# A change to a kernel

A Trainium2 kernel in raw Bass. Each change is traced through the code before it is run; then its result is given, and at the end why.

## The inputs

From the reference program:

~~~python
D_MODEL = 1024
BATCH = 1
SEQ = 1024
DEPTH = 1
N_MIXERS = 4
EPS = 1e-6
LN_EPS = 1e-5
CHUNK = 128
D_FF = 4 * D_MODEL
GM_WIDTH = 2 * D_MODEL
GM_GROUPS = 8
GM_GDIM = GM_WIDTH // GM_GROUPS
S5_WIDTH = D_MODEL
S5_GROUP = 16
S5_GROUPS = S5_WIDTH // S5_GROUP
S5_STATE = 64
S5_DT_MIN = 1e-3
S5_DT_MAX = 1e-1
RET_HEADS = max(4, D_MODEL // 256)
RET_DK = D_MODEL // RET_HEADS
RET_DV = 2 * RET_DK
RET_QD = RET_HEADS * RET_DK
RET_VD = RET_HEADS * RET_DV
ROPE_BASE = 10000.0
SC_WIDTH = D_MODEL
CONV_WIDTH = 3
kernel_name = "interleaved_hybrid_gmlp_s5_retnet_shortconv"
~~~

The reference program's inputs, by name, type and shape:

~~~text
x: float32 [1, 1024, 1024]
norm1_g: float32 [1, 1024]
norm2_g: float32 [1, 1024]
mlp_w1: float32 [1, 1024, 4096]
mlp_w2: float32 [1, 4096, 1024]
final_g: float32 [1024]
a_w_in: float32 [1, 1024, 4096]
a_ln_g: float32 [1, 2048]
a_ws: float32 [1, 8, 128, 128]
a_bs: float32 [1, 8, 128]
a_w_out: float32 [1, 2048, 1024]
b_w_in: float32 [0, 1024, 1024]
b_log_dt: float32 [0, 64]
b_a_re: float32 [0, 64, 64]
b_a_im: float32 [0, 64, 64]
b_b_re: float32 [0, 64, 64, 16]
b_b_im: float32 [0, 64, 64, 16]
b_c_re: float32 [0, 64, 16, 64]
b_c_im: float32 [0, 64, 16, 64]
b_d: float32 [0, 1024]
b_w_glu: float32 [0, 1024, 2048]
c_w_in: float32 [0, 1024, 6144]
c_gn_g: float32 [0, 2048]
c_w_out: float32 [0, 2048, 1024]
d_w_in: float32 [0, 1024, 3072]
d_conv_w: float32 [0, 3, 1, 1024]
d_w_out: float32 [0, 1024, 1024]
~~~

## The kernel

This version passes the check below. Parts that the changes do not touch are left out, as marked.

~~~python
from contextlib import ExitStack
import concourse.bass as bass
from concourse import mybir
F32 = mybir.dt.float32
F32R = mybir.dt.float32r
ALU = mybir.AluOpType
ACT = mybir.ActivationFunctionType
P = 128
T = 1024
D = 1024
W = 2 * D
F = 4 * D
GROUPS = 8
NB = 512
# ... lines 15 to 18 left out
QT = NB // P
# ... lines 20 to 24 left out
SUMMED = [2, 3, 4, 5, 6, 7]
S_SINGLE = ["a11", "a12", "s2", "s1", "s3", "s4", "a22"]
S_DOUBLE = ["a11", "s1", "s2", "s4", "s3", "a12", "a22"]
COMBOS = ["a12", "s2", "s1", "s3", "s4", "a22"]
REGIONS = ["a11", "a12", "a22", "s2", "s3", "s4", "s1"]
BLOCKS = ["c11", "c22", "c12", "c21"]
# ... lines 31 to 34 left out
def slot(n, pos):
    return 7 * n + pos + (7 if n >= 4 else 0)
def slot_double(d, pos):
    return 28 + pos if d == 0 else 63 + 7 * (d - 1) + pos
def unit(n, pos, k):
    return 4 * (7 * n + pos) + k + (56 if n >= 4 else 0)
def unit_double(d, pos, k):
    return (112 if d == 0 else 280 + 56 * (d - 1)) + 8 * pos + k
# ... lines 43 to 48 left out
def acted_count(n, blk, m):
    i = BLOCKS.index(blk)
    return (12 * n if n < 4 else 48 + 16 * (n - 4)) + 4 * i + m + 1
def relu_count(n, blk, m):
    return 12 * (n - 4) + 4 * BLOCKS.index(blk) + m + 1
def block_piece(n, blk, m):
# ... lines 55 to 60 stand in the diff
def trunk(nc, x, norm1_g, norm2_g, mlp_w1, mlp_w2, final_g, a_w_in, a_ln_g, a_ws, a_bs, a_w_out, out):
    x_v = x.rearrange("a (m p) d -> p (a m) d", p=P)
    out_v = out.rearrange("a (m p) d -> p (a m) d", p=P)
    w_in_v = a_w_in.rearrange("a (k p) c -> p (a k) c", p=P)
    w_out_v = a_w_out.rearrange("a (e p) c -> p (a e) c", p=P)
# ... lines 66 to 68 left out
    with ExitStack() as ctx:
# ... lines 70 to 75 left out
        HALF = 8192
# ... lines 77 to 81 left out
        def region(name):
            return BASE + REGION * REGIONS.index(name)
        high = {s: at(f"{s}_high", [P, QT, NB], region(s), F32R) for s in REGIONS}
        low = {s: at(f"{s}_low", [P, QT, NB], region(s) + HALF, F32R) for s in REGIONS}
        raw_a11 = at("raw_a11", [P, QT, NB], region("s3"))
        raw_a21 = at("raw_a21", [P, QT, NB], region("s3") + HALF)
        raw_s3 = at("raw_s3", [P, QT, NB], region("s3") + HALF)
        raw_a12 = at("raw_a12", [P, QT, NB], region("s4"))
        raw_s2 = at("raw_s2", [P, QT, NB], region("s4") + HALF)
        raw_s4 = at("raw_s4", [P, QT, NB], region("s4") + HALF)
        raw_s1 = at("raw_s1", [P, QT, NB], region("s1") + HALF)
        raw_a22 = at("raw_a22", [P, QT, NB], region("a22") + HALF)
        raw_of = {"a12": raw_a12, "s2": raw_s2, "s1": raw_s1, "s3": raw_s3, "s4": raw_s4, "a22": raw_a22}
        junk_a = at("junk_a", [P, 4, D], region("s1"))
        junk_b = at("junk_b", [P, 4, D], region("s2"))
# ... lines 97 to 100 left out
        quarter = [view(q_at + HALF * i, QT) for i in range(4)]
        pair_b11 = view(region("s2"), 2 * QT)
        pair_b12 = view(region("s3"), 2 * QT)
        pair_b22 = view(region("s4"), 2 * QT)
        pair_t2 = view(region("s1"), 2 * QT)
        left3 = view(region("a22"), QT)
        rows = at("rows", [P, MT, D], r_at)
        block_of = {"c11": rows[:, 0:4, 0:NB], "c12": rows[:, 0:4, NB:], "c21": rows[:, 4:8, 0:NB],
                    "c22": rows[:, 4:8, NB:]}
# ... lines 110 to 152 left out
        ps = ctx.enter_context(nc.psum_tensor("banks", [P, BANKS, NB], F32))
# ... lines 154 to 189 left out
        sum_stored = {s: sem(f"sum_stored_{s}") for s in REGIONS}
# ... lines 191 to 195 left out
        low_done = sem("low_done")
        combo_high = sem("combo_high")
        combo_low = sem("combo_low")
        combo_sum = sem("combo_sum")
# ... lines 200 to 204 left out
        s_summed = sem("s_summed")
# ... lines 206 to 224 left out
        landed = {}
        def set_of(s):
            return range(4 * (s % 2), 4 * (s % 2) + 4)
# ... lines 228 to 231 left out
        def left_buffer(d, half):
            turn = half + (14 if d == 2 else 0)
# ... lines 234 to 249 left out
        Y_FINAL = {"c12": 3, "c22": 4, "c11": 5, "c21": 6}
        def filled(eng, what, bank):
            eng.wait_ge(full[bank], fill[what, bank] + 1)
        def emptied(eng, what, bank):
            eng.wait_ge(drained[bank], fill[what, bank] + 1)
# ... lines 255 to 263 left out
        def _(pe):
# ... lines 265 to 269 left out
            def products(bank, stat_high, stat_low, mov_high, mov_low, start, stop, begins):
# ... lines 271 to 275 left out
                last = nc.tensor.matmul(ps[:, bank, :], stat_low, mov_high, start=False, stop=stop,
                                        skip_group_check=True)
                if stop:
                    last.then_inc(full[bank], 1)
            def single_unit(n, pos, k):
# ... lines 281 to 286 left out
                pe.wait_ge(low_done, unit(n, pos, k) + 1)
# ... lines 288 to 300 left out
            def double_unit(d, pos, k):
                pe.wait_ge(low_done, unit_double(d, pos, k) + 1)
                e = (k + 2) % 4
                left, right = (0, 1) if left_first(d, pos, k) else (1, 0)
# ... lines 305 to 324 left out
            def turn(n, blk, banks):
# ... lines 326 to 339 left out
            def single(n):
                for pos in range(7):
# ... lines 342 to 350 left out
                    if pos == 3 and kind(n) == "u":
                        if n == 2:
                            for bank in other_set(0)[0:2]:
                                emptied(pe, "ws", bank)
                        mini(n, "c11")
                    for k in range(4):
                        single_unit(n, pos, k)
                        if n == 0 and pos == 0 and k < 3:
                            turn(0, ["a12", "a21", "a22"][k], set_of(1))
                        if n == 4 and pos == 0 and k == 1:
                            turn(4, "a22", set_of(slot(4, 1)))
                        if pos == 0 and k == 2 and n == 3:
                            mini(2, "c21")
                        if pos == 6 and k == 1 and kind(n) == "u":
                            mini(n, "c22")
                if kind(n) == "u":
                    mini(n, "c12")
            def double(d):
                for pos in range(7):
                    if d == 0 and pos == 5:
                        turn(4, "a11", set_of(slot_double(0, 5)))
                    for k in range(8):
# ... lines 373 to 375 left out
                        if d == 0 and pos == 6 and k == 2:
                            turn(4, "a21", set_of(slot_double(0, 5)))
                        if d == 0 and pos == 6 and k == 5:
                            turn(4, "a12", set_of(slot_double(0, 5)))
# ... lines 380 to 387 left out
            turn(0, "a11", set_of(1))
# ... lines 389 to 396 left out
        def _(sp):
            counts = {}
            def load(key, dst, src, signal, name):
                counts[name] = counts.get(name, 0) + 16
                landed[key] = (signal, counts[name])
                sp.dma_start(dst, src).then_inc(signal, 16)
            def load_weight(n, b):
                i = places(n)["b11" if b == "b21 again" else b]
                load((b, n), quarter[i][:, :, :], weight(n, b[0:3]), quarter_landed[i], f"quarter{i}")
# ... lines 406 to 411 left out
            def load_left(d, half):
                pos, h = half // 2, half % 2
                n = summed_of(d, h)
                s = S_DOUBLE[pos]
                b = left_buffer(d, half)
# ... lines 417 to 423 stand in the diff
                    old = half - 3
                    sp.wait_ge(low_done, unit_double(d, old // 2, 4 * (old % 2) + 3) + 1)
                elif d == 2:
                    old = half + 11
                    sp.wait_ge(low_done, unit_double(1, old // 2, 4 * (old % 2) + 3) + 1)
                elif half == 2:
                    n = 3 if d == 0 else 7
                    filled(sp, ("product", n, 6), set_of(slot(n, 6))[3])
                else:
                    n = 3 if d == 0 else 7
                    sp.wait_ge(low_done, unit(n, 4 + half, 3) + 1)
            def store_sum(n, s, src):
                sp.dma_start(sums_of(n, s), src).then_inc(sum_stored[s], 16)
            def block_ready(n, blk):
                if kind(n) == "u":
                    sp.wait_ge(gated, block_piece(n - 2, blk, 3))
                elif kind(n) == "v" and blk == "c21":
                    for bank in chain_set(n):
                        emptied(sp, ("product", n, 6), bank)
                else:
                    sp.wait_ge(acted, acted_count(n, blk, 3))
            def store_block(n, blk):
# ... lines 446 to 448 left out
                else:
                    store_sum(n, {"c11": "a11", "c22": "a22", "c12": "a12"}[blk], block_of[blk])
            def store_s(n, i):
                s, src = [("s3", spare[:, :, :]), ("s1", block_of["c21"]), ("s2", block_of["c22"]),
                          ("s4", block_of["c12"])][i]
                sp.wait_ge(s_summed, s_sum(n, i))
                store_sum(n, s, src)
# ... lines 456 to 462 left out
            def previous_rest(n):
                if n >= 0 and kind(n) == "u":
                    store_block(n, "c22")
# ... lines 466 to 468 left out
            def single(n):
                prev = n - 1 if n != 4 else -1
                previous_rest(prev)
                if prev in SUMMED:
                    store_s(prev, 0)
                if prev in SUMMED:
                    store_s(prev, 1)
                    store_s(prev, 2)
                if kind(n) == "u":
                    if prev in SUMMED:
                        sp.wait_ge(sum_stored["s3"], 16 * (SUMMED.index(prev) + 1))
                    load_v(n, "c11")
                if prev in SUMMED:
# ... lines 482 to 488 stand in the diff
                    load_v(n, "c12")
                sp.wait_ge(low_done, unit(n, 3, 3) + 1)
                load_weight(n, "b21 again")
                if n in (3, 7):
                    filled(sp, ("product", n, 2), set_of(slot(n, 2))[3])
# ... lines 494 to 496 left out
                if kind(n) == "u":
                    for bank in other_set(n):
                        filled(sp, ("mini", n, "c11"), bank)
                    load_v(n, "c22")
                    store_block(n, "c11")
                if n not in (3, 7):
                    sp.wait_ge(low_done, unit(n, 4, 3) + 1)
# ... lines 504 to 506 left out
                    sp.wait_ge(low_done, unit(n, 5, 3) + 1)
                    load_weight(n + 1, "b21")
                else:
# ... lines 510 to 512 left out
                    filled(sp, ("product", n, 4), set_of(slot(n, 4))[3])
# ... lines 514 to 516 left out
                if kind(n) != "u":
                    store_block(n, "c22")
                if n not in (3, 7):
                    sp.wait_ge(low_done, unit(n, 6, 3) + 1)
                    load_weight(n + 1, "b22")
                else:
                    filled(sp, ("product", n, 5), set_of(slot(n, 5))[3])
# ... lines 524 to 526 left out
                if kind(n) == "u":
                    for bank in other_set(n):
                        filled(sp, ("mini", n, "c22"), bank)
                    load_v(n, "c21")
            def load_rows(d, blk):
                load(("rows", d, blk), block_of[blk],
                     {"c11": x_v[:, 0:4, 0:NB], "c12": x_v[:, 0:4, NB:], "c21": x_v[:, 4:8, 0:NB],
                      "c22": x_v[:, 4:8, NB:]}[blk] if d == 0 else y_of(blk), rows_landed[blk], f"rows_{blk}")
            def double(d):
                def left(half):
                    left_freed(d, half)
                    load_left(d, half)
                if d < 2:
                    n = 3 if d == 0 else 7
                    last = 16 * (SUMMED.index(n) + 1)
                    previous_rest(n)
                    left(2)
                    store_s(n, 0)
                    sp.wait_ge(sum_stored["a11"], last)
# ... lines 546 to 556 stand in the diff
                else:
                    left(2)
                    left(3)
                if d == 0:
                    for bank in chain_set(3):
# ... lines 562 to 564 left out
                left(4)
                sp.wait_ge(low_done, unit_double(d, 1, 7) + 1)
                sp.wait_ge(t_summed, t_sum_double(d, 3))
                load_pair(d, "b21")
                for half in (5, 6):
                    left(half)
                if d == 0:
                    sp.wait_ge(t_summed, t_sum(3, 3))
                    load_weight(4, "b11")
                    sp.wait_ge(low_done, unit(3, 6, 3) + 1)
                    load_weight(4, "b21")
                for half in (7, 8):
                    left(half)
                if d == 1:
                    sp.wait_ge(low_done, unit_double(1, 3, 7) + 1)
                    sp.wait_ge(t_summed, t_sum_double(1, 5))
                    load_pair(2, "b22")
                for half in (9, 10):
                    left(half)
                if d == 1:
                    sp.wait_ge(low_done, unit_double(1, 4, 7) + 1)
# ... lines 586 to 589 left out
                for half in (11, 12):
                    left(half)
                if d == 1:
                    sp.wait_ge(low_done, unit_double(1, 5, 7) + 1)
# ... lines 594 to 596 left out
                left(13)
# ... lines 598 to 600 left out
                if d == 0:
                    y_final(sp, "c22")
                    sp.dma_start(y_of("c22"), block_of["c22"]).then_inc(y_stored["c22"], 16)
                    y_final(sp, "c11")
                    sp.dma_start(y_of("c11"), block_of["c11"]).then_inc(y_stored["c11"], 16)
                    sp.wait_ge(low_done, unit_double(0, 6, 3) + 1)
                    load_weight(4, "b12")
                    sp.wait_ge(low_done, unit_double(0, 6, 7) + 1)
# ... lines 609 to 634 left out
        def _(act):
# ... lines 636 to 639 left out
            def right_ready(n, pos):
                if pos in (0, 1, 5):
                    act.wait_ge(*landed[["b11", "b21", "", "", "", "b22"][pos], n])
                else:
                    act.wait_ge(t_summed, t_sum(n, {2: 1, 3: 0, 4: 2, 6: 3}[pos]))
            def right_place(n, pos):
                return quarter[places(n)[{0: "b11", 1: "b21", 2: "b21", 3: "b11", 4: "b12", 5: "b22", 6: "b21"}[pos]]]
            def split_high(n, pos, k):
                if pos == 7:
                    n, pos = n + 1, 0
                u = unit(n, pos, k)
                right_ready(n, pos)
                if n == 4 and pos == 0 and k < 2:
                    act.wait_ge(unit_begun, done(unit_double(0, 6, 6)))
                elif n == 4 and pos == 0:
                    filled(act, ("double", 0, 6), set_of(slot_double(0, 6))[3])
                elif u >= 4 and k < 3:
                    act.wait_ge(unit_begun, done(u - 4))
                elif u >= 4:
                    before = (n, pos - 1) if pos else (n - 1, 6)
                    filled(act, ("product", *before), set_of(slot(*before))[3])
                nc.scalar.activation(ring_high[k][:, :], right_place(n, pos)[:, k, :], ACT.Copy)\
                  .then_inc(high_done, 1)
            def split_pair_high(d, pos, k):
# ... lines 664 to 670 stand in the diff
                    act.wait_ge(t_summed, t_sum_double(d, {1: 0, 2: 2, 4: 4, 6: 6}[pos] + h))
                j = 8 * pos + k
                last = 3 if d == 0 else 7
                if d < 2 and j < 2:
                    filled(act, ("product", last, 1), set_of(slot(last, 1))[3])
                elif d < 2 and j == 2:
                    act.wait_ge(unit_begun, done(u - 5))
                elif d < 2 and j == 3:
                    filled(act, ("product", last, 6), set_of(slot(last, 6))[3])
                elif k != 3:
                    act.wait_ge(unit_begun, done(u - 4))
                else:
                    before = (d, pos - 1) if pos else (d - 1, 6)
                    filled(act, ("double", *before), set_of(slot_double(*before))[3])
                nc.scalar.activation(pair_high[(k + 2) % 4][:, :, :], pair_of(d, pos, k), ACT.Copy)\
                  .then_inc(high_done, 1)
            def next_high(n, k):
                if n in (3, 7):
                    split_pair_high(0 if n == 3 else 1, 0, k)
                else:
                    split_high(n, 7, k)
            def evict_turned(n, blk, banks):
                dst = {"a11": raw_a11, "a12": raw_a12, "a21": raw_a21, "a22": raw_a22}[blk]
                kb = int(blk[2]) - 1
                if n == 4 and blk in ("a11", "a12"):
                    act.wait_ge(low_done, unit_double(0, 4 if blk == "a11" else 3, 7) + 1)
                for k in range(4):
                    f = 4 * kb + k if n == 0 else 4 * (1 - kb) + k
                    gain = g1[:, f:f + 1] if n == 0 else g2[:, f:f + 1]
                    filled(act, ("turn", n, blk), banks[k])
                    nc.scalar.activation(dst[:, k, :], ps[:, banks[k], :], ACT.Copy, scale=gain)\
                      .then_inc(drained[banks[k]], 1)
            def high_a11(n, banks):
                for k in range(4):
                    emptied(act, ("turn", n, "a11"), banks[k])
                    nc.scalar.activation(high["a11"][:, k, :], raw_a11[:, k, :], ACT.Copy).then_inc(combo_high, 1)
            def high_combo(n, s):
                if s == "a12":
                    for bank in set_of(1 if n == 0 else slot_double(0, 5)):
                        emptied(act, ("turn", n, s), bank)
                    if n == 4:
                        act.wait_ge(unit_begun, done(unit_double(0, 6, 5)))
                elif s == "a22":
# ... lines 714 to 720 stand in the diff
                banks = set_of(slot(n, pos))
                if n in (1, 2):
                    act.wait_ge(v_stored[blk], 16 * n)
                    act.wait_ge(ln_counted, block_piece(n - 1, blk, 3))
                elif n == 4:
                    act.wait_ge(y_stored[blk], 16)
                elif n > 2:
                    act.wait_ge(s_summed, s_sum(n - 1, 0))
                    act.wait_ge(sum_stored[["a11", "s4", "s2"][i]], 16 * (SUMMED.index(n - 1) + 1))
# ... lines 730 to 733 left out
            def finished(n, blk, m):
                pos = {"c11": 1, "c22": 4, "c12": 5, "c21": 6}[blk]
                bank = set_of(slot(n, pos))[m]
# ... lines 737 to 739 left out
                emptied(act, ("product", n, pos), bank)
                return block_of[blk][:, m, :]
            def activate(n, blk):
                banks = chain_set(n)
                if blk == "c21":
                    if n == 1:
                        act.wait_ge(v_stored["c21"], 16)
                        act.wait_ge(ln_counted, block_piece(0, "c21", 3))
                    elif n == 4:
                        act.wait_ge(y_stored["c21"], 16)
                    elif kind(n) == "u":
# ... lines 751 to 757 stand in the diff
                        nc.scalar.activation(block_of[blk][:, m, :], src, ACT.Gelu_apprx_tanh)\
                          .then_inc(drained[banks[m]] if blk == "c21" else acted, 1)
                    return
                for m in range(4):
                    src = finished(n, blk, m)
                    nc.scalar.activation(block_of[blk][:, m, :], src, ACT.Relu)\
                      .then_inc(drained[banks[m]] if blk == "c21" else relued, 1)
                for m in range(4):
                    if blk == "c21":
                        emptied(act, ("product", n, 6), banks[m])
# ... lines 768 to 770 left out
            def normalise(n, blk):
                tb = int(blk[1]) - 1
                held = block_of["c21"] if blk == "c12" else spare
                act.wait_ge(*landed["v", n, blk])
# ... lines 775 to 779 left out
            def square_rows(d, blk, sums, signal):
                tb, fb = int(blk[1]) - 1, int(blk[2]) - 1
                pos = Y_FINAL[blk]
                if blk == "c12":
                    act.wait_ge(sum_stored["s3"], 32 if d == 0 else 16 * len(SUMMED))
                for m in range(4):
                    emptied(act, ("double", d, pos), set_of(slot_double(d, pos))[m])
                    nc.scalar.activation(spare[:, m, :], block_of[blk][:, m, :], ACT.Square,
                                         accum_out=sums[:, fb, 4 * tb + m:4 * tb + m + 1]).then_inc(signal, 1)
            def single(n):
                if n == 0:
                    evict_turned(0, "a12", set_of(1))
                    high_combo(0, "a12")
                    split_high(0, 1, 0)
                    evict_turned(0, "a21", set_of(1))
                    split_high(0, 1, 1)
                    evict_turned(0, "a22", set_of(1))
                    split_high(0, 1, 2)
                    split_high(0, 1, 3)
                elif n == 4:
                    high_combo(4, "a12")
                    split_high(4, 1, 0)
                    evict_turned(4, "a22", set_of(slot(4, 1)))
                    split_high(4, 1, 1)
                    square_rows(0, "c21", y_sq, y_squared)
                    split_high(4, 1, 2)
                    split_high(4, 1, 3)
                else:
                    activate(n - 1, "c21")
                    split_high(n, 1, 0)
                    if kind(n - 1) == "u":
# ... lines 811 to 819 stand in the diff
                split_high(n, 2, 3)
                if n == 2:
                    act.wait_ge(ln_step, MT + 1)
                    nc.scalar.activation(ln_std[:, :], ln_ve[:, :], ACT.Sqrt).then_inc(ln_rooted, 1)
                split_high(n, 3, 0)
                if n in (0, 4):
                    high_combo(n, "s1")
                if kind(n) == "u":
                    normalise(n, "c11")
                split_high(n, 3, 1)
                activate(n, "c11")
                split_high(n, 3, 2)
                split_high(n, 3, 3)
                split_high(n, 4, 0)
                if n in (0, 4):
                    high_combo(n, "s3")
                split_high(n, 4, 1)
                snap(n, 1)
# ... lines 838 to 850 stand in the diff
                    high_combo(n, "a22")
                if kind(n) == "u":
                    normalise(n, "c12")
                split_high(n, 6, 1)
                activate(n, "c22")
                split_high(n, 6, 2)
                split_high(n, 6, 3)
# ... lines 858 to 862 left out
            def double(d):
                for pos in range(7):
                    if pos == 0 and d < 2:
                        activate(3 if d == 0 else 7, "c21")
                    if pos == 5 and d == 0:
                        evict_turned(4, "a11", set_of(slot_double(0, 5)))
# ... lines 869 to 874 left out
                    if pos == 5 and d == 0:
                        high_a11(4, set_of(slot_double(0, 5)))
                    split_pair_high(d, pos, 6)
                    if pos == 5 and d != 1:
                        square_rows(d, "c22", y_sq if d == 0 else o_sq, y_squared if d == 0 else o_squared)
                    if pos == 6 and d == 0:
                        evict_turned(4, "a21", set_of(slot_double(0, 5)))
# ... lines 882 to 884 left out
                    if pos == 6 and d == 0:
                        evict_turned(4, "a12", set_of(slot_double(0, 5)))
                    for k in range(4):
                        if pos < 6 or d == 1:
                            split_pair_high(d, pos + 1, k)
                        elif d == 0:
                            split_high(3, 7, k)
# ... lines 892 to 905 left out
            split_high(0, 0, 0)
            emptied(act, "gains", 7)
# ... lines 908 to 910 left out
            split_high(0, 0, 1)
            square_x(5)
            root_x(4)
            split_high(0, 0, 2)
            square_x(6)
            root_x(5)
            split_high(0, 0, 3)
# ... lines 918 to 934 left out
        def _(dve):
            def mean_x(m):
                c = slice(m, m + 1)
                dve.wait_ge(x_squared, m + 1)
                nc.vector.tensor_scalar(x_ms[:, c], x_sq[:, c], 1.0 / D, EPS, ALU.mult, ALU.add)\
# ... lines 940 to 947 left out
            def right_place(n, pos):
                return quarter[places(n)[{0: "b11", 1: "b21", 2: "b21", 3: "b11", 4: "b12", 5: "b22", 6: "b21"}[pos]]]
            def split_low(n, pos, k):
                if pos == 7:
                    n, pos = n + 1, 0
                dve.wait_ge(high_done, unit(n, pos, k) + 1)
                nc.vector.tensor_tensor(ring_low[k][:, :], right_place(n, pos)[:, k, :],
                                        ring_high[k][:, :].bitcast(F32), ALU.subtract).then_inc(low_done, 1)
            def split_pair_low(d, pos, k):
                if pos == 7:
                    d, pos = d + 1, 0
                e = (k + 2) % 4
                dve.wait_ge(high_done, unit_double(d, pos, k) + 1)
                nc.vector.tensor_tensor(pair_low[e][:, :, :], pair_of(d, pos, k), pair_high[e][:, :, :].bitcast(F32),
                                        ALU.subtract).then_inc(low_done, 1)
            def next_low(n, k):
                if n in (3, 7):
                    split_pair_low(0 if n == 3 else 1, 0, k)
                else:
                    split_low(n, 7, k)
            def sum_t(n, i):
                q = {b: quarter[i][:, :, :] for b, i in places(n).items()}
                if i == 0:
                    dve.wait_ge(*landed["b12", n])
                    dve.wait_ge(low_done, unit(n, 0, 3) + 1)
                    args = q["b11"], q["b12"], q["b11"]
                elif i == 1:
                    dve.wait_ge(*landed["b22", n])
                    dve.wait_ge(t_summed, t_sum(n, 0))
                    dve.wait_ge(low_done, unit(n, 1, 3) + 1)
                    args = q["b21"], q["b22"], q["b11"]
                elif i == 2:
                    dve.wait_ge(t_summed, t_sum(n, 0))
                    args = q["b12"], q["b22"], q["b12"]
                else:
                    dve.wait_ge(*landed["b21 again", n])
                    dve.wait_ge(low_done, unit(n, 2, 3) + 1)
                    args = q["b21"], q["b11"], q["b21"]
                nc.vector.tensor_tensor(*args, ALU.subtract).then_inc(t_summed, 1)
            def sum_t_double(d, i, h):
                c = slice(4 * h, 4 * h + 4)
                if i == 0:
                    dve.wait_ge(*landed["b11", d, h])
                    dve.wait_ge(*landed["b12", d, h])
                    dve.wait_ge(low_done, unit_double(d, 0, 4 * h + 3) + 1)
                    args = pair_b11[:, c], pair_b12[:, c], pair_b11[:, c]
                elif i == 1:
                    dve.wait_ge(*landed["b22", d, h])
                    dve.wait_ge(t_summed, t_sum_double(d, h))
                    args = pair_t2[:, c], pair_b22[:, c], pair_b11[:, c]
                elif i == 2:
                    dve.wait_ge(t_summed, t_sum_double(d, h))
                    args = pair_b12[:, c], pair_b22[:, c], pair_b12[:, c]
                else:
                    dve.wait_ge(*landed["b21", d, h])
                    dve.wait_ge(low_done, unit_double(d, 2, 4 * h + 3) + 1)
                    args = pair_t2[:, c], pair_b11[:, c], pair_t2[:, c]
                nc.vector.tensor_tensor(*args, ALU.subtract).then_inc(t_summed, 1)
            def low_a11(n, k):
                dve.wait_ge(combo_high, (10 if n == 4 else 0) + k + 1)
                nc.vector.tensor_tensor(low["a11"][:, k, :], raw_a11[:, k, :], high["a11"][:, k, :].bitcast(F32),
                                        ALU.subtract).then_inc(combo_low, 1)
            def low_combo(n, s):
                dve.wait_ge(combo_high, combo_high_count(n, s))
# ... lines 1012 to 1030 stand in the diff
                pos = {"c11": 1, "c22": 4, "c12": 5}[blk]
                kept = {"c11": 0, "c22": 3, "c12": 2}[blk]
                for m in range(4):
                    bank = set_of(slot(n, pos))[m]
                    emptied(dve, ("product", n, kept), set_of(slot(n, kept))[m])
                    filled(dve, ("product", n, pos), bank)
                    nc.vector.tensor_tensor(block_of[blk][:, m, :], ps[:, bank, :], block_of[blk][:, m, :], ALU.add)\
                      .then_inc(drained[bank], 1)
            ADD_TO = ["c11", "c22", "c12", "c12", "c22", "c11", "c21"]
            def add_rows(d, pos):
                blk = ADD_TO[pos]
                tb = int(blk[1]) - 1
                before = {3: (d, 2), 4: (d, 1), 5: (d, 0)}.get(pos)
                if before is None and d < 2:
                    dve.wait_ge(*landed["rows", d, blk])
                elif before is None:
                    before = d - 1, Y_FINAL[blk]
                for m in range(4):
                    bank = set_of(slot_double(d, pos))[m]
                    filled(dve, ("double", d, pos), bank)
                    if before:
                        emptied(dve, ("double", *before), set_of(slot_double(*before))[m])
                    piece = block_of[blk][:, m, :]
                    if d == 0:
                        nc.vector.tensor_tensor(piece, ps[:, bank, :], piece, ALU.add).then_inc(drained[bank], 1)
                    else:
                        nc.vector.scalar_tensor_tensor(
                            out=piece, in0=ps[:, bank, :], scalar=y_r2[:, 4 * tb + m:4 * tb + m + 1], in1=piece,
                            op0=ALU.mult, op1=ALU.add).then_inc(drained[bank], 1)
            def count_v(n, blk):
                tb, fb = int(blk[1]) - 1, int(blk[2]) - 1
                for m in range(4):
                    if blk == "c21":
                        emptied(dve, ("product", n, 6), chain_set(n)[m])
# ... lines 1065 to 1068 left out
            def gate(n, blk, m):
# ... lines 1070 to 1077 left out
                nc.vector.scalar_tensor_tensor(
                    out=scratch[:, j % 2, :].rearrange("p (c t) -> p c t", t=P),
                    in0=ps[:, banks[m], :].rearrange("p (c t) -> p c t", t=P), scalar=ln_g[:, f:f + 1],
                    in1=bias[:, g:g + 1, :].to_broadcast([P, QT, P]), op0=ALU.mult, op1=ALU.add)\
                  .then_inc(drained[banks[m]], 1)
            def sum_s(n, i):
                last = SUMMED.index(n)
                c = block_of
                if i == 0:
                    if kind(n) == "u":
                        dve.wait_ge(gated, block_piece(n - 2, "c21", 3))
                    else:
                        dve.wait_ge(acted, acted_count(n, "c21", 3))
# ... lines 1091 to 1096 stand in the diff
                    dve.wait_ge(sum_stored["a22"], 16 * (last + 1))
                    dve.wait_ge(s_summed, s_sum(n, 0))
                    args = c["c22"], c["c22"], spare[:, :, :], ALU.subtract
                else:
                    dve.wait_ge(sum_stored["a12"], 16 * (last + 1))
                    dve.wait_ge(s_summed, s_sum(n, 2))
                    args = c["c12"], c["c12"], c["c22"], ALU.subtract
                nc.vector.tensor_tensor(*args).then_inc(s_summed, 1)
            def single(n):
                prev = n - 1 if n not in (0, 4) else -1
                summed = prev in SUMMED
                if n == 0:
                    low_combo(0, "a12")
# ... lines 1110 to 1116 stand in the diff
                elif n == 4:
                    add_rows(0, 6)
# ... lines 1119 to 1125 stand in the diff
                    split_low(4, 1, 3)
                else:
                    if kind(prev) == "u":
                        for m in range(4):
                            gate(prev, "c12", m)
                    split_low(n, 1, 0)
                    sum_t(n, 0)
                    split_low(n, 1, 1)
                    if kind(prev) == "u":
                        gate(prev, "c21", 0)
                        gate(prev, "c21", 1)
                    split_low(n, 1, 2)
                    if kind(prev) == "u":
                        gate(prev, "c21", 2)
                        gate(prev, "c21", 3)
                    split_low(n, 1, 3)
                sum_t(n, 1)
                split_low(n, 2, 0)
                if n in (0, 4):
                    low_combo(n, "s2")
# ... lines 1146 to 1151 stand in the diff
                if summed:
                    sum_s(prev, 2)
                split_low(n, 2, 3)
                if n in (1, 2):
                    count_v(prev, "c21")
                if n == 2:
# ... lines 1158 to 1162 left out
                    nc.vector.tensor_scalar(ln_ve[:, :], ln_mv[:, :, 1], LN_EPS, None, ALU.add).then_inc(ln_step, 1)
# ... lines 1164 to 1169 left out
                split_low(n, 3, 0)
                if n in (0, 4):
                    low_combo(n, "s1")
                split_low(n, 3, 1)
                if summed:
                    sum_s(prev, 3)
                split_low(n, 3, 2)
                sum_t(n, 2)
                split_low(n, 3, 3)
# ... lines 1179 to 1182 left out
                        nc.vector.tensor_copy(ws_t[:, 4 * i:4 * i + 4, :],
                                              ps[:, bank, :].rearrange("p (g s) -> p g s", s=P))\
                          .then_inc(drained[bank], 1)
                if n == 2:
                    dve.wait_ge(bias_landed, 16)
# ... lines 1188 to 1211 stand in the diff
                if n in (0, 4):
                    low_combo(n, "a22")
                split_low(n, 6, 1)
                split_low(n, 6, 2)
                split_low(n, 6, 3)
                add_block(n, "c12")
                next_low(n, 0)
                if n < 2:
                    count_v(n, "c22")
                next_low(n, 1)
                if kind(n) == "u":
                    gate(n, "c22", 0)
                    gate(n, "c22", 1)
                next_low(n, 2)
                if kind(n) == "u":
                    gate(n, "c22", 2)
                    gate(n, "c22", 3)
# ... lines 1229 to 1231 left out
            def double(d):
                last = {0: 3, 1: 7}.get(d)
                if d == 0:
                    for m in range(4):
                        gate(3, "c12", m)
                    sum_t_double(d, 0, 0)
                    split_pair_low(d, 0, 4)
                    split_pair_low(d, 0, 5)
                    for m in range(4):
                        gate(3, "c21", m)
# ... lines 1242 to 1260 stand in the diff
                else:
                    add_rows(1, 6)
                    sum_t_double(d, 0, 0)
                    for k in range(4, 8):
                        split_pair_low(d, 0, k)
                    sum_t_double(d, 0, 1)
                    for k in range(4):
                        split_pair_low(d, 1, k)
                for pos in range(1, 7):
                    if d == 1 and pos == 1:
                        dve.wait_ge(y_squared, 16)
                        nc.vector.tensor_scalar(y_ms_a[:, :], y_sq[:, 1, :], 1.0 / D, EPS, ALU.mult, ALU.add)\
                          .then_inc(y_step, 1)
                        dve.wait_ge(y_step, 1)
                        nc.vector.scalar_tensor_tensor(out=y_ms[:, :], in0=y_sq[:, 0, :], scalar=1.0 / D,
                                                       in1=y_ms_a[:, :], op0=ALU.mult, op1=ALU.add).then_inc(y_step, 1)
                        dve.wait_ge(y_step, 2)
                        nc.vector.reciprocal(y_r2[:, :], y_ms[:, :]).then_inc(y_step, 1)
                        dve.wait_ge(y_step, 3)
                    add_rows(d, pos - 1)
                    for k in range(4, 8):
# ... lines 1282 to 1289 stand in the diff
                        elif d == 0:
                            split_low(3, 7, k)
            def finish(first):
                m = 0 if first else 4
                c = slice(m, m + 4)
                if first:
                    dve.wait_ge(o_squared, 8)
                    nc.vector.tensor_scalar(o_ms_a[:, :], o_sq[:, 1, :], 1.0 / D, EPS, ALU.mult, ALU.add)\
# ... lines 1298 to 1301 left out
                nc.vector.scalar_tensor_tensor(out=o_ms[:, c], in0=o_sq[:, 0, c], scalar=1.0 / D, in1=o_ms_a[:, c],
                                               op0=ALU.mult, op1=ALU.add).then_inc(o_step, 1)
# ... lines 1304 to 1317 left out
            split_low(0, 0, 0)
            for k in range(4):
                low_a11(0, k)
            split_low(0, 0, 1)
# ... lines 1322 to 1324 left out
            split_low(0, 0, 2)
            mean_x(6)
            scale_x(5)
            split_low(0, 0, 3)
# ... lines 1329 to 1342 left out
        def _(pool):
# ... lines 1344 to 1350 left out
            for n in (2, 3):
                for blk in BLOCKS:
                    for m in range(4):
                        j = block_piece(n - 2, blk, m) - 1
                        bank = (chain_set(n) if blk == "c21" else other_set(n))[m]
                        if blk == "c21":
                            emptied(pool, ("product", n, 6), bank)
                        else:
                            pool.wait_ge(acted, acted_count(n, blk, m))
                        emptied(pool, ("mini", n, blk), bank)
# ... lines 1361 to 1363 left out
def kernel(**inputs):
# ... lines 1365 to 1369 left out
    arrays, args = {}, []
    for name in _INS:
        a = _np.ascontiguousarray(inputs[name])
        arrays[f"in_{name}_dram"] = a
        args.append(nc.dram_tensor(f"in_{name}_dram", a.shape, _mybir.dt.from_np(a.dtype), kind="ExternalInput").ap())
    args.append(nc.dram_tensor("out_0_dram", (1, T, D), F32, kind="ExternalOutput").ap())
# ... lines 1376 to 1378 left out
~~~

## The check

Each version is built for the chip and then run in the instruction-level simulator with its race detector on. The run must end, and the outputs must be finite and agree with the reference within bounds. A version can fail by a data race, a semaphore race, a deadlock, NaN or inf, wrong values, a read of memory that it has not written, or a refusal by the build. The simulator fills memory that was never written with NaN and refuses most reads of bytes that still belong to an earlier tile.

## Change 1, to the kernel above

~~~diff
--- before.py
+++ after.py
@@ -55,6 +55,8 @@
     return 16 * n + 4 * BLOCKS.index(blk) + m + 1
 def s_sum(n, i):
     return 4 * SUMMED.index(n) + i + 1
+def stored(s, n):
+    return 16 * (SUMMED.index(n) + (0 if s == "s1" and n > 3 else 1))
 def places(n):
     odd = n in (1, 3, 4, 6)
     return {"b11": 2 if odd else 0, "b21": 3 if odd else 1, "b12": 0 if odd else 2, "b22": 1 if odd else 3}
@@ -417,7 +419,7 @@
                 dst = left3 if b == 2 else quarter[(0 if d == 0 else 2) + b]
                 signal = left3_landed if b == 2 else quarter_landed[(0 if d == 0 else 2) + b]
                 name = "left3" if b == 2 else f"quarter{(0 if d == 0 else 2) + b}"
-                sp.wait_ge(sum_stored[s], 16 * (SUMMED.index(n) + 1))
+                sp.wait_ge(sum_stored[s], stored(s, n))
                 load(("left", d, half), dst[:, :, :], sums_of(n, s), signal, name)
             def left_freed(d, half):
                 if half >= 3:
@@ -482,7 +484,7 @@
                     store_s(prev, 3)
                 if kind(n) == "u":
                     if prev in SUMMED:
-                        sp.wait_ge(sum_stored["s1"], 16 * (SUMMED.index(prev) + 1))
+                        sp.wait_ge(sum_stored["s1"], stored("s1", prev))
                     else:
                         sp.wait_ge(v_stored["c21"], 16 * (prev + 1))
                         sp.wait_ge(ln_counted, block_piece(prev, "c21", 3))
@@ -546,11 +548,16 @@
                     if d == 1:
                         sp.wait_ge(y_stored["c11"], 16)
                     load_rows(d, "c11")
-                    for i in (1, 2, 3):
-                        store_s(n, i)
-                    left(3)
+                    if d == 1:
+                        store_s(n, 1)
+                        left(3)
+                    store_s(n, 2)
+                    store_s(n, 3)
                     for blk, s in (("c22", "s2"), ("c12", "s4"), ("c21", "s1")):
-                        sp.wait_ge(sum_stored[s], last)
+                        if d == 0 and blk == "c21":
+                            sp.wait_ge(s_summed, s_sum(n, 1))
+                        else:
+                            sp.wait_ge(sum_stored[s], stored(s, n))
                         if d == 1:
                             sp.wait_ge(y_stored[blk], 16)
                         load_rows(d, blk)
@@ -664,7 +671,10 @@
                 if pos == 7:
                     d, pos = d + 1, 0
                 u, h = unit_double(d, pos, k), k // 4
-                act.wait_ge(*landed["left", d, 2 * pos + h])
+                if d == 0 and pos == 1 and h == 1:
+                    act.wait_ge(s_summed, s_sum(3, 1))
+                else:
+                    act.wait_ge(*landed["left", d, 2 * pos + h])
                 if pos in (0, 3, 5):
                     act.wait_ge(*landed[["b11", "", "", "b22", "", "b21"][pos], d, h])
                 else:
@@ -714,7 +724,7 @@
                     for bank in set_of(1 if n == 0 else slot(4, 1)):
                         emptied(act, ("turn", n, s), bank)
                 else:
-                    act.wait_ge(combo_sum, (4 if n == 4 else 0) + {"s1": 1, "s2": 2, "s3": 3, "s4": 4}[s])
+                    act.wait_ge(combo_sum, (4 if n == 4 else 0) + {"s3": 3, "s2": 2, "s1": 3, "s4": 4}[s])
                 nc.scalar.activation(high[s][:, :, :], raw_of[s][:, :, :], ACT.Copy).then_inc(combo_high, 1)
             def snap(n, i):
                 pos, blk = [(0, "c11"), (2, "c12"), (3, "c22")][i]
@@ -751,7 +761,7 @@
                         for bank in other_set(n):
                             filled(act, ("mini", n, "c12"), bank)
                     elif n > 4:
-                        act.wait_ge(sum_stored["s1"], 16 * (SUMMED.index(n - 1) + 1))
+                        act.wait_ge(sum_stored["s1"], stored("s1", n - 1))
                 if kind(n) != "hid":
                     for m in range(4):
                         src = finished(n, blk, m)
@@ -811,9 +821,9 @@
                         normalise(n - 1, "c21")
                     for k in range(1, 4):
                         split_high(n, 1, k)
-                split_high(n, 2, 0)
                 if n in (0, 4):
                     high_combo(n, "s2")
+                split_high(n, 2, 0)
                 split_high(n, 2, 1)
                 snap(n, 0)
                 split_high(n, 2, 2)
@@ -838,13 +848,13 @@
                 split_high(n, 4, 2)
                 split_high(n, 4, 3)
                 split_high(n, 5, 0)
+                if n in (0, 4):
+                    high_combo(n, "s4")
                 if kind(n) == "u":
                     normalise(n, "c22")
                 split_high(n, 5, 1)
                 snap(n, 2)
                 split_high(n, 5, 2)
-                if n in (0, 4):
-                    high_combo(n, "s4")
                 split_high(n, 5, 3)
                 split_high(n, 6, 0)
                 if n in (0, 4):
@@ -1012,19 +1022,21 @@
                 nc.vector.tensor_tensor(low[s][:, :, :], raw_of[s][:, :, :], high[s][:, :, :].bitcast(F32),
                                         ALU.subtract).then_inc(combo_low, 1)
             def sum_combo(n, s):
-                if s == "s1":
-                    for blk in ("a21", "a22"):
-                        late = slot(4, 1) if blk == "a22" else slot_double(0, 5)
-                        for bank in set_of(1 if n == 0 else late):
-                            emptied(dve, ("turn", n, blk), bank)
-                    args = raw_s1[:, :, :], raw_a21[:, :, :], raw_a22[:, :, :], ALU.add
+                before = 4 if n == 4 else 0
+                if s == "s3":
+                    for bank in set_of(1 if n == 0 else slot_double(0, 5)):
+                        emptied(dve, ("turn", n, "a21"), bank)
+                    args = raw_s3[:, :, :], raw_a11[:, :, :], raw_a21[:, :, :], ALU.subtract
                 elif s == "s2":
-                    dve.wait_ge(combo_sum, (4 if n == 4 else 0) + 1)
-                    args = raw_s2[:, :, :], raw_s1[:, :, :], raw_a11[:, :, :], ALU.subtract
-                elif s == "s3":
-                    args = raw_s3[:, :, :], raw_a11[:, :, :], raw_a21[:, :, :], ALU.subtract
-                else:
-                    dve.wait_ge(combo_sum, (4 if n == 4 else 0) + 2)
+                    for bank in set_of(1 if n == 0 else slot(4, 1)):
+                        emptied(dve, ("turn", n, "a22"), bank)
+                    dve.wait_ge(combo_sum, before + 1)
+                    args = raw_s2[:, :, :], raw_a22[:, :, :], raw_s3[:, :, :], ALU.subtract
+                elif s == "s1":
+                    dve.wait_ge(combo_sum, before + 2)
+                    args = raw_s1[:, :, :], raw_s2[:, :, :], raw_a11[:, :, :], ALU.add
+                else:
+                    dve.wait_ge(combo_sum, before + 3)
                     args = raw_s4[:, :, :], raw_a12[:, :, :], raw_s2[:, :, :], ALU.subtract
                 nc.vector.tensor_tensor(*args).then_inc(combo_sum, 1)
             def add_block(n, blk):
@@ -1091,6 +1103,9 @@
                     if last:
                         dve.wait_ge(sum_stored["s3"], 16 * last)
                     args = spare[:, :, :], c["c11"], c["c21"], ALU.subtract
+                elif i == 1 and n == 3:
+                    dve.wait_ge(low_done, unit_double(0, 0, 3) + 1)
+                    args = quarter[0][:, :, :], c["c21"], c["c22"], ALU.add
                 elif i == 1:
                     args = c["c21"], c["c21"], c["c22"], ALU.add
                 elif i == 2:
@@ -1110,7 +1125,7 @@
                     sum_t(0, 0)
                     split_low(0, 1, 0)
                     split_low(0, 1, 1)
-                    sum_combo(0, "s1")
+                    sum_combo(0, "s3")
                     split_low(0, 1, 2)
                     sum_combo(0, "s2")
                     split_low(0, 1, 3)
@@ -1119,7 +1134,6 @@
                     low_combo(4, "a12")
                     sum_t(4, 0)
                     split_low(4, 1, 0)
-                    sum_combo(4, "s1")
                     split_low(4, 1, 1)
                     sum_combo(4, "s2")
                     split_low(4, 1, 2)
@@ -1146,6 +1160,8 @@
                 if summed:
                     sum_s(prev, 0)
                 split_low(n, 2, 1)
+                if n in (0, 4):
+                    sum_combo(n, "s1")
                 if summed:
                     sum_s(prev, 1)
                 split_low(n, 2, 2)
@@ -1188,24 +1204,21 @@
                 if kind(n) == "u":
                     for m in range(4):
                         gate(n, "c11", m)
-                if n in (0, 4):
-                    sum_combo(n, "s3")
                 split_low(n, 4, 0)
                 split_low(n, 4, 1)
                 if n in (0, 4):
                     low_combo(n, "s3")
+                    sum_combo(n, "s4")
                 if n < 2:
                     count_v(n, "c11")
                 split_low(n, 4, 2)
                 split_low(n, 4, 3)
                 split_low(n, 5, 0)
+                split_low(n, 5, 1)
                 if n in (0, 4):
-                    sum_combo(n, "s4")
-                split_low(n, 5, 1)
+                    low_combo(n, "s4")
                 sum_t(n, 3)
                 split_low(n, 5, 2)
-                if n in (0, 4):
-                    low_combo(n, "s4")
                 split_low(n, 5, 3)
                 add_block(n, "c22")
                 split_low(n, 6, 0)
@@ -1242,19 +1255,20 @@
                     split_pair_low(d, 0, 6)
                     split_pair_low(d, 0, 7)
                     sum_t_double(d, 0, 1)
+                    split_pair_low(d, 1, 0)
                     sum_s(3, 0)
-                    split_pair_low(d, 1, 0)
                     sum_s(3, 1)
                     split_pair_low(d, 1, 1)
-                    sum_s(3, 2)
                     split_pair_low(d, 1, 2)
-                    sum_s(3, 3)
                     split_pair_low(d, 1, 3)
                 elif d == 1:
                     sum_t_double(d, 0, 0)
-                    for i in range(4):
-                        split_pair_low(d, 0, 4 + i)
-                        sum_s(7, i)
+                    split_pair_low(d, 0, 4)
+                    sum_s(7, 0)
+                    split_pair_low(d, 0, 5)
+                    sum_s(7, 1)
+                    split_pair_low(d, 0, 6)
+                    split_pair_low(d, 0, 7)
                     sum_t_double(d, 0, 1)
                     for k in range(4):
                         split_pair_low(d, 1, k)
@@ -1282,8 +1296,12 @@
                         split_pair_low(d, pos, k)
                         if k < 6 and pos in (1, 2, 4):
                             sum_t_double(d, {1: 1, 2: 2, 4: 3}[pos], k - 4)
+                        if k >= 6 and pos == 1 and d < 2:
+                            sum_s(last, k - 4)
                         if d == 0 and pos == 5:
                             low_a11(4, k - 4)
+                    if pos == 6 and d == 0:
+                        sum_combo(4, "s3")
                     for k in range(4):
                         if pos < 6 or d == 1:
                             split_pair_low(d, pos + 1, k)
~~~

### Trace

1. The hunks, in order.
 - `stored(s, n)`: new count, one store fewer for "s1" when n > 3.
 - `load_left`: waits `stored(s, n)` on `sum_stored[s]`.
 - `single` on SP: the "s1" wait uses `stored`.
 - `double` on SP: for d 0, no store of s1 and no `left(3)`; row block c21 waits `s_summed`.
 - `split_pair_high`: unit group (0,1,h=1) waits `s_sum(3, 1)` instead of a landed load.
 - `high_combo`: new `combo_sum` thresholds, s3:3, s2:2, s1:3, s4:4.
 - `activate`: "s1" wait uses `stored`.
 - ACT `single`: high s2 before split (2,0); high s4 after (5,0).
 - `sum_combo`: order s3, s2, s1, s4 with new operands.
 - `sum_s`: i 1, n 3 writes `quarter[0]`.
 - DVE `single` and `double`: sums moved; `sum_s(last, 2)` and `(last, 3)` go to pos 1, k 6 and 7; `sum_combo(4, "s3")` goes to the end of pos 6 of double 0.

2. Algebra of the sums. Before: s1 = a21+a22, s2 = s1−a11, s3 = a11−a21, s4 = a12−s2. After: s2 = a22−(a11−a21), s1 = s2+a11 = a21+a22. These are the same values. Operands are SBUF F32 tiles of [P, QT, NB], legal on VectorE.

3. Do the new sums destroy an operand too early? `raw_s3` lies on `raw_a21`; nothing reads a21 after s3. `high["s3"]` lies on `raw_a11`, which s1 reads as third sum; high s3 waits 3, so that closes. `low["s3"]` lies on `raw_s3`, which s2 reads; the low pass waits for high s3, hence for three sums. `raw_s4` lies on `raw_s2`: its readers are s1, high s2 and low s2. DVE runs low s2 after (2,0), s1 after (2,1), and s4 only after low s3, whose `combo_high` count includes high s2 and s1. `high["s4"]` lies on `raw_a12`, read by s4, and waits 4. `low["a22"]` lies on `raw_a22`, and its pass comes at pos 6, after s2. Closed.

4. Who writes the operands first? At n 0, `low_a11` waited on `combo_high`, which ACT raises after a11 has drained, so a11 is visible to s3. s3 itself waits for turn a21, s2 for turn a22. ACT evicts a21 before split (0,1,1), a22 before (0,1,2); DVE asks for s3 after (1,1) and s2 after (1,2). No cycle.

5. The `combo_sum` chain: n 0 gives 1 to 4. At n 4, s3 raises 5; s2 waits `before + 1` = 5, s1 waits 6, s4 waits 7. ACT asks 7, 6, 7, 8 for s3, s2, s1, s4. Increments come only from DVE, in that order.

6. Can ACT and DVE lock at the moved passes? ACT: s2, (2,0), (2,1), …, (3,0), s1, …, (4,0), s3, (4,1), …, (5,0), s4, (5,1). DVE: s2 sum before (1,3) at n 0 and before (1,2) at n 4; low s2 after (2,0); s1 sum after (2,1); low s1 after (3,0); low s3 and s4 sum after (4,1); low s4 after (5,1). Each ACT wait needs only DVE work whose ACT inputs are earlier in ACT's list. The low order still follows `COMBOS`. Closed.

7. `sum_combo(4, "s3")` in double 0: DVE has finished (0,6,7). ACT's a21 eviction precedes its a12 eviction and the splits of n 4. The PE turn of a21 stands after unit (6,2), and its banks are those of pos 5, which `add_rows(0, 5)` empties at the start of DVE's pos 6. The bytes are the second half of `pair_b12`, already handed over for a21. `raw_s1`, over `pair_t2`'s second half, is now written later than before, after unit (4,2,1). Closed.

8. `quarter[0]` for s1 of n 3. Is that the buffer pos 1, h 1 reads? `left_buffer`'s return is left out. `left_freed` fixes it: half 0 waits unit pos 4 (b12 of n 3, quarter 0), half 1 pos 5 (b22, quarter 1), half 2 the last product (region a22, `left3`), and half 3 waits for half 0. So half 3 is buffer 0, `quarter[0]`. `sum_s` repeats exactly that release, `unit_double(0, 0, 3) + 1`; a low count implies the matching high read as well. The rows block and the quarter have the same [P, 4, NB] form that the store and reload carried.

9. Readers of that write: ACT waits `s_sum(3, 1)`. DVE's own low pass waits `high_done` of (0,1,4), which follows it, so the same-engine read after write has a semaphore chain; the Trainium skill's VectorE page warns that the pipeline drain alone would not make such a read safe. The next write is half 6, after `unit_double(0, 1, 7) + 1`. `landed` counts are built by `load`, so the missing load shifts them consistently.

10. `stored` by hand. Stores of s1: n 2, 4, 5, 6, 7. n 2 gives 16, n 4 gives 32, n 7 gives 80 = five stores. `stored("s1", 3)` would be 32, but double 0 branches away from it for c21 and never calls `left(3)`. The printed waits on "s1" all use `stored`. Closed for the printed lines.

11. `sum_s(3, 2)` and `(3, 3)` now run after `add_rows(0, 0)`. That touches c11 only; these sums read c22, spare, c12. c11 is reloaded after `store_s(n, 0)` waited on `s_sum(3, 0)`, the last reader of c11. c22 is overwritten by rows only after SP waited `s_sum(3, 3)` for the s4 store, so its read by i 3 is covered; c12 waits for the stored s4. c21's readers are i 0 and i 1, covered by `s_sum(3, 1)`. Spare is next written by a square pass behind later drains.

12. Deadlock through SP: SP stands at `store_s(n, 2)` until DVE passes (0,1,6). Does DVE need a load behind that point? `add_rows(0, 0)` needs rows c11: issued before. `sum_t_double(0, 1, h)` needs the b22 pair. Its load line is left out; the wait `filled(sp, ("product", n, 5), …)` in `single` for n 3 and 7 frees region s4, which is `pair_b22`, so it belongs there, before double. Highs (1,4) to (1,7) need s1, b11's t sums and `unit_begun`, none behind SP. Left half 4 is needed first at (0,2,0), after `sum_s(3, 3)`. The load under `chain_set(3)` is left out; no printed wait ahead of (0,1,7) names it.

13. The same for d 1: SP stores s1 and loads half 3 before stores 2 and 3. DVE makes i 0 and 1 within pos 0, so half 3 can land for (1,1,4). `add_rows(1, 0)` uses c11, issued earlier. `sum_s(7, 0)` waits 80 on s3, which n 2 to 6 supply. Closed.

14. `sum_s(3, 0)` moved behind low (1,0): that needs left half 2, which SP issues before `store_s(3, 0)`. No cycle.

15. Weighing: the riskiest new access is the VectorE write to `quarter[0]`, closed by the wait on `unit_double(0, 0, 3) + 1` and ACT's wait on `s_sum(3, 1)`. The riskiest order, sums 2 and 3 behind SP's stores, closes as long as the b22 pair is loaded in `single`. No fault was found in the printed lines; the forecast is a pass.

Verdict before the run: it passes the check (chance of passing: 83 in 100).

### Result

The version passed the check.

## Why change 1 passed

A near version failed with a data race:

~~~text
RaceCondition: Single-core race (core 0)
WRITE(rows_74) without proper synchronization with prior op READ(rows_74) which is DVE instruction #324, but this WRITE is only synchronized with DVE instructions through #322. The current op is SDMA packets on HWDGE queue of SP (qSPDynamicHW) engines 0,1,2,3,4,5,6,7,8,9,10,11,12,13,14,15 (#68 on engine 0).
Prior Instruction I-9376 : DVE TensorTensor wait:S[s_summed]>=7 out=[dt.float32@rows_74_set+512:[[8192, 128], [1024, 4], [1, 512]]] in=[dt.float32@rows_74_set+512:[[8192, 128], [1024, 4], [1, 512]], dt.float32@rows_74_set+4608:[[8192, 128], [1024, 4], [1, 512]]] op=AluOpType.subtract  update:S[s_summed]++1
[cut]
~~~

From that version to this one:

~~~diff
--- before.py
+++ after.py
@@ -552,7 +552,7 @@
                         store_s(n, 1)
                         left(3)
+                    store_s(n, 2)
+                    store_s(n, 3)
                     for blk, s in (("c22", "s2"), ("c12", "s4"), ("c21", "s1")):
-                        if blk != "c21":
-                            store_s(n, 2 if blk == "c22" else 3)
                         if d == 0 and blk == "c21":
                             sp.wait_ge(s_summed, s_sum(n, 1))
~~~

The easiest place to break was the reload of row block c22 in `double`, while `sum_s` for i 3 still reads c22: `args = c["c12"], c["c12"], c["c22"], ALU.subtract`. The change moves that sum after `split_pair_low` k 7 of pos 1.

What keeps it right is `store_s(n, 3)` placed before the `for blk, s in` loop. It runs `sp.wait_ge(s_summed, s_sum(n, i))`, for n 3 the value 8, before any of c22, c12 and c21 is reloaded.

The near version put the stores inside the loop. There c22 was reloaded after `store_s(n, 2)`, which waits only for 7, and after `sum_stored["s2"]`. The message shows the rest: the prior read is a DVE subtract with `wait:S[s_summed]>=7`, output at element 512 (c12) and second input at 4608 (4 × 1024 + 512, c22). That is `sum_s(3, 3)`. The write was ordered only through DVE #322, and the read is #324; the gap of two fits `sum_s(3, 2)`, a low split, `sum_s(3, 3)`. The writing DMA is likely the c22 load, since the message does not name it.

The deciding rule, from the message, is that a write must be synchronized with the earlier read. The pass is a simulator result.

On a chip. No chip run of this version is shown, and a pass in the simulator leaves that open.

The trace in hindsight. The forecast was right. Step 11 decided it: "c22 is overwritten by rows only after SP waited `s_sum(3, 3)` for the s4 store" is exactly the order that the near version lacked. Step 15 named the write to `quarter[0]` as the riskiest access instead; no run shown tests that one alone.

Step 12 rested on left-out lines for the place of the b22 pair load and for the load under `chain_set(3)`; the pass settles that no deadlock arose there. Step 8 inferred the buffer of half 3 from `left_freed` because the return of `left_buffer` is left out; the pass fits that reading. The counts recomputed in step 10 (16, 32 and 80) and step 13 (80) hold.

To carry over. When a sum is moved later past a DMA queue's reloads, find every buffer the sum reads as well as the one it writes, and check that the reload is synchronized with that sum itself, by its own count or a later one of the same engine, not only with an earlier sum through the store of its result.
